# A change to a kernel

A Trainium2 kernel in raw Bass. Each change is traced through the code before it is run; then its result is given, and at the end why.

## The inputs

From the reference program:

~~~python
D_MODEL = 1024
BATCH = 1
SEQ = 1024
DEPTH = 1
CHUNK = 64
MIX_WIDTH = D_MODEL
POOL_WIDTH = MIX_WIDTH // 2
POOL_WINDOWS = (2, 4, 8, 16)
POOL_GROUPS = len(POOL_WINDOWS)
POOL_GROUP_DIM = POOL_WIDTH // POOL_GROUPS
HGRN_WIDTH = MIX_WIDTH - POOL_WIDTH
HGRN_EXPAND = 128
HGRN_HEADS = HGRN_WIDTH // HGRN_EXPAND
HGRN_DK = HGRN_EXPAND
HGRN_DV = HGRN_WIDTH // HGRN_HEADS
IN_COLS = POOL_WIDTH + 4 * HGRN_WIDTH
D_FF = 2816
CONV_WIDTH = 3
LN_EPS = 1e-5
RMS_EPS = 1e-6
ALPHA = (2.0 * DEPTH) ** 0.25
BETA = (8.0 * DEPTH) ** -0.25
_first_inputs = first_inputs
_narrow_inputs = first_inputs
MIX_WIDTH_2 = D_MODEL
ATTN_WIDTH = MIX_WIDTH_2 // 2
CONV_WIDTH_2 = MIX_WIDTH_2 - ATTN_WIDTH
HEAD_DIM = 64
N_ATTN_HEADS = ATTN_WIDTH // HEAD_DIM
N_CONV_GROUPS = CONV_WIDTH_2 // HEAD_DIM
CONV_KERNEL = 31
D_FF_2 = 4 * D_MODEL
Q_BLOCK = 128
EPS = 1e-6
IN_COLS_2 = 3 * ATTN_WIDTH + 2 * CONV_WIDTH_2 + N_ATTN_HEADS
_first_inputs_2 = second_inputs
CTX_LEN = 256
G_A = 4
def setup_inputs(seed=0):
    out = dict(first_inputs(seed))
    for name, value in second_inputs(seed + 1).items():
        if name != "x":
            out[name + "_2"] = value
    for name, value in third_inputs(seed + 2).items():
        if name != "x":
            out[name + "_3"] = value
    return out
def setup_inputs(seed=0):
    import zlib
    import numpy as np
    out = dict(_drawn_inputs(seed))
    spreads = {}
    factors = {}
    for name, (base, spread) in spreads.items():
        noise = np.random.default_rng([zlib.crc32(name.encode()), seed]).standard_normal(out[name].shape)
        drawn = base * np.exp(spread * noise) if base else spread * noise
        out[name] = __import__('jax').numpy.asarray(drawn.astype(out[name].dtype))
    for name, factor in factors.items():
        out[name] = (out[name] * factor).astype(out[name].dtype)
    return out
~~~

## The kernel

This version passes the check below. Parts that the changes do not touch are left out, as marked.

~~~python
from contextlib import ExitStack, contextmanager
import numpy as np
import concourse.bass as bass
from concourse import mybir
from concourse.alu_op_type import AluOpType as ALU
ACT = mybir.ActivationFunctionType
F32 = mybir.dt.float32
F32R = mybir.dt.float32r
AX_X = mybir.AxisListType.X
ds = bass.ds
P = 128
D = 1024
# ... lines 13 to 35 left out
    at, n = {}, 0
    for name, width in param_spec():
        at[name] = (n, width)
        n += width
    return at, n
class Core:
    def __init__(self, nc, ctx, inputs, out):
        self.nc, self.inp, self.out = nc, inputs, out
        def sb(name, shape, dt=F32):
            return ctx.enter_context(nc.sbuf_tensor(name, shape, dt))
        base = nc.sbuf_base + -nc.sbuf_base % 32
        sb("arena", [P, 51, T])
        def over(name, first, shape, dt=F32):
            return nc.alloc_sbuf_tensor_at(name, shape, dt, offset=base + first * T * 4)
        self.X = over("residual", 0, [P, KT, T])
        self.H = over("gemm_input", 8, [P, KT, T])
# ... lines 52 to 56 left out
        self.MR = over("mixer_r", 28, [P, KT, T], F32R)
        self.hidR = over("hidden_r", 16, [P, 8, T], F32R)
        self.WR = over("weights_r", 44, [P, 4, T], F32R)
        self.PW = over("pairs", 36, [P, 12, T])
        self.PWR = over("pairs_r", 36, [P, 12, T], F32R)
# ... lines 62 to 89 left out
        self.landed = [ctx.enter_context(nc.semaphore(f"slab_landed_{i}")) for i in range(4)]
        self.loads = [0] * 4
        self.retired, self.stages = [], 0
    def vec(self, name, j=0, n=1):
        at = param_columns()[0][name][0]
# ... lines 95 to 120 left out
    def load_pair(self, sp, slot, dst, name, i):
        src = self.inp[name][i * P:(i + 1) * P, :].rearrange("p (a n) -> p a n", n=T)
        sp.dma_start(dst, src).then_inc(self.landed[slot], 16)
    def follow_slabs(self, sp):
        sp.dma_start(self.PW[:, 10, :], self.inp["w_in_3"][0:P, 0:T]).then_inc(self.landed[0], 16)
    def follow_round(self, act, done):
        act.wait_ge(self.landed[0], self.follow_at + 16)
        act.activation(self.PWR[:, 11, :], self.PW[:, 10, :], ACT.Copy).then_inc(done, 1)
    def follow_split(self, dve, rounded, done):
        dve.wait_ge(rounded, 1)
        dve.tensor_tensor(self.PWR[:, 10, :], self.PW[:, 10, :], self.PWR[:, 11, :].bitcast(F32), ALU.subtract).then_inc(done, 1)
    def first_pairs(self, sp, name):
        for i in range(2):
            self.load_pair(sp, i, self.PW[:, 4 + 4 * i:8 + 4 * i:2, :], name, i)
    def load(self, sp, slot, name, i):
# ... lines 136 to 138 left out
        sp.dma_start(dst, w[ds(i * P, P), :]).then_inc(self.landed[slot], 16)
def plain_project_pe(c, pe, products, drained, loops, rhs, g0=0, tokens=T):
# ... lines 141 to 143 left out
    base = list(c.loads)
    with pe.Fori(0, loops) as i:
        for slot in range(2):
            pe.wait_ge(c.landed[slot], base[slot] + 16 + i * 16)
# ... lines 148 to 155 left out
    for slot in range(2):
        c.loads[slot] += 16 * loops
def plain_token_major_pe(c, pe, products, drained, slot, rhs, g0, tiles=NC_):
    pe.wait_ge(c.landed[slot], c.loads[slot] + 16)
# ... lines 160 to 166 left out
    c.loads[slot] += 16
def refill(c, sp, products, name, first, loops, g0=0):
    if loops > 1:
        with sp.Fori(1, loops) as i:
            for slot in range(2):
                sp.wait_ge(products, g0 + 4 * (slot + 1) - 8 + i * 8)
                c.load(sp, slot, name, first + slot + i * 2)
# ... lines 174 to 210 left out
    one = c.ones[:, 0:1].unsqueeze(2).to_broadcast(list(x.shape))
    return pool.tensor_tensor(out, x, one, ALU.mult)
class Split:
    def __init__(self, c, pool, products, w_step, w_ready, pieces=None):
        self.c, self.pool, self.products, self.w_step, self.w_ready = c, pool, products, w_step, w_ready
        self.pieces = pieces
        self.base, self.slab, self.steps, self.wholes, self.last = list(c.loads), 0, 0, 0, None
    def split(self, raw, parts, step, count=1):
        pool_round(self.c, self.pool, parts[0], raw).then_inc(self.w_step, 1)
        self.pool.wait_ge(self.w_step, step)
        self.pool.tensor_tensor(parts[1], raw, parts[0].bitcast(F32), ALU.subtract).then_inc(self.w_ready, count)
    def halves(self, loops, g0):
        c, pool = self.c, self.pool
        with pool.Fori(0, loops) as i:
            for j in range(4):
                m, at = j % 2, self.slab + j // 2
                if m == 0:
                    pool.wait_ge(c.landed[at % 2], self.base[at % 2] + 16 * (at // 2 + 1) + i * 16)
# ... lines 229 to 234 left out
        self.last = "halves"
    def half(self, g0, buf):
        c, pool, slot = self.c, self.pool, self.slab % 2
        pool.wait_ge(c.landed[slot], self.base[slot] + 16 * (self.slab // 2 + 1))
# ... lines 239 to 244 left out
        self.last = "half"
    def whole(self, g0):
        c, pool, slot = self.c, self.pool, self.slab % 2
        pool.wait_ge(c.landed[slot], self.base[slot] + 16 * (self.slab // 2 + 1))
        for x in range(2):
            if self.last == "whole" and x == 0:
                pool.wait_ge(self.pieces, self.wholes)
            elif self.last is not None:
# ... lines 253 to 258 left out
        self.last = "whole"
# ... lines 260 to 268 left out
def stream_done(c, slabs_):
    c.loads[0] += 16 * ((slabs_ + 1) // 2)
    c.loads[1] += 16 * (slabs_ // 2)
# ... lines 272 to 277 left out
def prefetch_after(c, sp, sem, value, loads):
    if type(loads) is str:
        c.first_pairs(sp, loads)
    elif callable(loads):
        loads(c, sp)
    elif loads:
        if sem is not None:
            sp.wait_ge(sem, value)
        for slot, w, i in loads:
            c.load(sp, slot, w, i)
def tile_of(buf, first=0):
    return lambda k, n: buf[:, first + k, n * HALF:(n + 1) * HALF]
def block1_project(c):
    M, H, S = c.M, c.H, c.small
# ... lines 292 to 295 left out
    with c.stage("products", "drained", "sig", "forget", "logf", "bounds", "exps", "pooled", "d_ready", "consts", "pw",
# ... lines 297 to 319 left out
        def _(act):
# ... lines 321 to 344 left out
            for g in range(4):
                for n in range(2):
                    act.wait_ge(products, PRE + 48 + 2 * g + n + 1)
                    act.activation(H[:, g, n * HALF:(n + 1) * HALF], c.PS[:, 2 * g + n, :], ACT.Identity,
# ... lines 349 to 359 left out
        def _(dve):
# ... lines 361 to 365 left out
            for n in range(2):
                dve.wait_ge(c.x_landed[n], 16)
                for k in range(KT):
                    half = slice(n * HALF, (n + 1) * HALF)
                    dve.wait_ge(hi_ready, n * KT + k + 1)
                    dve.tensor_tensor(c.XR[:, k, half], c.X[:, k, half], c.HR[:, k, half].bitcast(F32),
                                      ALU.subtract).then_inc(lo_ready, 1)
            dve.wait_ge(c.tables_landed, 64)
            dve.tensor_scalar(c.masks[:, LEVELS:, :], c.masks[:, LEVELS:, :], 1.0, 2.0 ** 100, ALU.subtract,
# ... lines 375 to 382 left out
            dve.tensor_tensor(S[:, 0:4], lb[:, 0:4], S[:, 16:20], ALU.subtract)
            dve.tensor_tensor(S[:, 4:8], lb[:, 4:8], S[:, 16:20], ALU.subtract).then_inc(bounds, 1)
# ... lines 385 to 391 left out
            for g in range(4):
# ... lines 393 to 399 left out
                then(dve.tensor_tensor(fix, fix, M[:, g, 0:16], ALU.subtract))
                then(dve.scalar_tensor_tensor(out=M[:, g, :], in0=a, scalar=1.0 / 2 ** (g + 1), in1=M[:, g, :],
                                              op0=ALU.mult, op1=ALU.subtract))
# ... lines 403 to 408 left out
            for h in range(4):
                dve.wait_ge(forget, h + 1)
                dve.tensor_scalar(H[:, 4 + h, :], M[:, 8 + h, :], -1.0, 1.0, ALU.mult, ALU.add).then_inc(forget, 1)
# ... lines 412 to 417 left out
def block1_hgrn(c, prefetch):
    M, H, PS = c.M, c.H, c.PS
# ... lines 420 to 426 left out
    with c.stage("v_ready", "d_ready", "e_ready", "w_ready", "scores_done", "masked", "o_done", "squared", "mean_done",
# ... lines 428 to 513 left out
        def _(dve):
            dve.sem_inc(o_consumed, 1)
            b = lambda h, m: M[:, ds(h + 8, 1), :].rearrange("p a (n m) -> p (a n) m", m=m)
            kk = lambda h, m: H[:, ds(h + 4, 1), :].rearrange("p a (n m) -> p (a n) m", m=m)
            qq = lambda h, m: M[:, ds(h + 4, 1), :].rearrange("p a (n m) -> p (a n) m", m=m)
            blocks = lambda a, m: a.rearrange("p (n m) -> p n m", m=m)
            def exponents(h, r):
# ... lines 521 to 525 left out
                dve.tensor_tensor(e[:, :, 0:m], ref, bv[:, :, 0:m], ALU.subtract)
                dve.tensor_tensor(e[:, :, m:2 * m], bv[:, :, m:2 * m], ref, ALU.subtract).then_inc(d_ready, 1)
# ... lines 528 to 549 left out
            def body(h, more):
# ... lines 551 to 560 left out
                dve.tensor_tensor(blocks(E[1], CH), bv[:, :, CH - 1:CH].to_broadcast([P, NC_, CH]), bv,
                                  ALU.subtract).then_inc(d_ready, 1)
# ... lines 563 to 588 left out
                dve.scalar_tensor_tensor(out=H[:, ds(h + 4, 1), :], in0=M[:, 1:2, :], scalar=c.vec("hgrn_gnorm"),
# ... lines 590 to 595 left out
class HalfNorm:
    def __init__(self, c, s, n, spec, before, prev, x_ready, banks=None, squares_in=None, carried=(), paired=0,
                 spilled=None):
# ... lines 599 to 619 left out
    def work(self, k):
        return (self.c.X if self.kind in ("x", "both") else self.c.H)[:, k, self.half]
    def hi(self, k):
        return (self.c.XR if self.kind == "next" else self.c.MR)[:, k, self.half]
# ... lines 624 to 644 left out
    def centre(self, dve, ks=range(KT)):
        if self.centred:
            if ks[0] == 0:
                self.wait(dve, "mean_done", self.mean0 + 1)
            for k in ks:
                dve.tensor_tensor(self.work(k), self.x(k), self.mean_bank, ALU.subtract).then_inc(self.s["centred"], 1)
# ... lines 651 to 662 left out
    def low(self, dve, k):
# ... lines 664 to 668 left out
        if self.lean:
            dve.scalar_tensor_tensor(out=self.c.HR[:, k, self.half], in0=self.work(k), scalar=self.b(k),
                                     in1=self.hi(k).bitcast(F32), op0=ALU.add, op1=ALU.subtract).then_inc(self.s["lo_ready"], 1)
            return
        dve.tensor_tensor(self.c.HR[:, k, self.half], self.work(k), self.hi(k).bitcast(F32),
                          ALU.subtract).then_inc(self.s["lo_ready"], 1)
# ... lines 675 to 730 left out
        self.steps, at = [], 0
# ... lines 732 to 773 left out
CHAIN_SEMS = ("split_hi", "split_ready", "mix_hi", "mix_lo", "wo_done", "wo_drained", "x_scaled", "up_done", "up_drained",
# ... lines 775 to 778 left out
def chain_stage(c, w_out, up, down, N, first, last, mix_scale=None, mix_gate=None, conv=False, bias=None, gate=None, alpha=None,
# ... lines 780 to 782 left out
    X, PS = c.X, c.PS
    base = list(c.loads)
# ... lines 785 to 787 left out
    halves = [slice(n * HALF, (n + 1) * HALF) for n in range(2)]
    two = len(first) == 2
    mix_src = mix_src or (lambda k: c.H[:, k, :])
# ... lines 791 to 804 left out
    landed_at, seen = {}, list(base)
# ... lines 806 to 810 left out
    def pair_tiles(t, slot, x):
        if slot == 3:
            return (c.M if t == "raw" else c.hidR)[:, x:4:2, :]
        return (c.PW if t == "raw" else c.PWR)[:, SLOT[slot] + x:SLOT[slot] + 4:2, :]
    def tiles_of(kind, ch):
        if kind == "down" and conv:
            b = 2 * (ch % 2)
            return c.PW[:, b, :], c.PWR[:, b, :], c.PWR[:, b + 1, :]
# ... lines 819 to 823 left out
        at = 2 * (ch % 2) + which if conv else 4 * (ch % 2) + 2 * which + m
# ... lines 825 to 834 left out
    with c.stage(*names) as (block, *sems):
# ... lines 836 to 840 left out
        (split_hi, split_ready, mix_hi, mix_lo, wo_done, wo_drained, x_scaled, up_done, up_drained, tail_kept, padded, zeroed,
         tap_done, conv_done, gelu_done, prod_done, hid_hi, hid_sq, hid_ready, down_done, down_drained) = [s.get(name) for name in CHAIN_SEMS]
        A, prev = [[], []], None
        for n in range(2):
            for spec in first:
# ... lines 846 to 848 left out
        for n in range(2):
            spread = dict(banks=(0, 0), squares_in=c.M[:, 12:16, :]) if follow is not None and n and not conv else {}
            prev = HalfNorm(c, s, n, last, A[n], prev, lambda k, n=n: (down_drained, down_at[E, n, k]), **spread)
# ... lines 852 to 856 left out
        def _(sp):
            def load_down(ch):
                if conv:
                    sp.dma_start(tiles_of("down", ch)[0], c.inp[down][ch * P:(ch + 1) * P, :]).then_inc(c.landed[2 + ch % 2], 16)
# ... lines 861 to 901 left out
            if side is not None:
                sp.wait_ge(up_done, up_at[E, 1, 1])
                sp.dma_start(c.PW[:, 8:10, :], c.ctx_norm.rearrange("p (a n) -> p a n", n=T)).then_inc(c.ctx_landed, 16)
                sp.wait_ge(c.ctx_landed, 16)
            if follow is not None and conv:
                sp.wait_ge(up_done, up_at[E - 1, 1, 1])
                c.load_pair(sp, 0, c.PW[:, 4:8:2, :], "w_in_2", 0)
                sp.wait_ge(up_done, up_at[E, 1, 1])
                c.load_pair(sp, 1, c.PW[:, 8:12:2, :], "w_in_2", 1)
# ... lines 911 to 933 left out
        def _(pe):
            def unit(out, w_lo, w_hi, n, ready=None):
                for k in range(KT):
# ... lines 937 to 939 left out
                    pe.matmul(out, w_hi[:, at], c.MR[:, k, halves[n]], start=k == 0, stop=False)
                    pe.matmul(out, w_hi[:, at], c.HR[:, k, halves[n]], start=False, stop=False)
                    mm = pe.matmul(out, w_lo[:, at], c.MR[:, k, halves[n]], start=False, stop=k == KT - 1)
# ... lines 943 to 1097 left out
        def _(act):
            def round_mix_pair(m):
                if m % 2 == 0:
                    act.wait_ge(c.landed[m // 2], landed_at["mix", m // 2])
                src, _, hi = mix_tiles(m)
                act.activation(hi, src, ACT.Copy).then_inc(split_hi, 1)
            def round_mix(n, ks):
                for k in ks:
                    act.activation(c.MR[:, k, halves[n]], mix_src(k)[:, halves[n]], ACT.Copy).then_inc(mix_hi, 1)
            def round_slab(kind, ch):
                slot = ch % 2 if kind == "up" else down_slot[ch]
                act.wait_ge(c.landed[slot], landed_at[kind, ch])
# ... lines 1110 to 1147 left out
            if lead is not None:
# ... lines 1149 to 1154 left out
                round_mix(1, range(3, 4))
            else:
                round_mix_pair(0)
                round_mix(0, range(0, 4))
                round_mix_pair(1)
                round_mix(0, range(4, 8))
                round_mix_pair(2)
                round_mix_pair(3)
                round_mix(1, range(8))
# ... lines 1164 to 1330 left out
        def _(dve):
            def split_mix_pair(m):
                dve.wait_ge(split_hi, split_at["mix", m])
                src, lo, hi = mix_tiles(m)
                dve.tensor_tensor(lo, src, hi.bitcast(F32), ALU.subtract).then_inc(split_ready, 1)
            def split_mix(n, ks):
                for k in ks:
                    dve.wait_ge(mix_hi, 8 * n + k + 1 if lead is None else 1)
                    dve.tensor_tensor(c.HR[:, k, halves[n]], mix_src(k)[:, halves[n]], c.MR[:, k, halves[n]].bitcast(F32),
                                      ALU.subtract).then_inc(mix_lo, 1)
            def split_slab(kind, ch):
                dve.wait_ge(split_hi, split_at[kind, ch])
                src, lo, hi = tiles_of(kind, ch)
                dve.tensor_tensor(lo, src, hi.bitcast(F32), ALU.subtract).then_inc(split_ready, 1)
# ... lines 1345 to 1362 left out
            def low_hidden(ch, n, m):
                dve.wait_ge(hid_hi if conv else hid_sq, hid_at[ch, n, m])
                dve.tensor_tensor(hid(1, ch, n, m), mixed[n][:, m, :], hid(0, ch, n, m).bitcast(F32),
                                  ALU.subtract).then_inc(hid_ready, 1)
# ... lines 1367 to 1411 left out
            if lead is not None:
# ... lines 1413 to 1418 left out
                split_mix(1, range(3, 4))
            else:
                split_mix_pair(0)
                split_mix(0, range(0, 4))
                split_mix_pair(1)
                split_mix(0, range(4, 8))
# ... lines 1425 to 1427 left out
                split_mix(1, range(0, 8))
# ... lines 1429 to 1526 left out
            for ch in range(2, E - 1 if conv else E):
# ... lines 1528 to 1542 left out
                else:
# ... lines 1544 to 1556 left out
                    if side is not None and ch == 2:
                        dve.wait_ge(s["ctx_mean"], 1)
                        mean = PS[:, 0, 0:CTX].unsqueeze(1).to_broadcast([P, KT, CTX])
                        dve.tensor_tensor(side.x, side.x, mean, ALU.subtract).then_inc(s["ctx_centred"], 1)
# ... lines 1561 to 1650 left out
    c.loads[:] = seen
def block2_project(c, final, norm):
    M, H, PS, TAPS = c.M, c.H, c.PS, 31
# ... lines 1654 to 1657 left out
    base = list(c.loads)
    halves = [slice(n * HALF, (n + 1) * HALF) for n in range(2)]
# ... lines 1660 to 1669 left out
    with c.stage("products", "drained", "split_hi", "split_ready", "u_ready", "taps", "row_step", "padded", "spilled_0",
# ... lines 1671 to 1678 left out
        def tiles(i):
            if i == 2:
                return M[:, 12:16:2, :], c.MR[:, 0:4:2, :], c.MR[:, 1:4:2, :]
            at, n = 4 + 4 * slot[i], 1 if i == GATE else 2
            return (c.PW[:, at:at + 2 * n:2, :], c.PWR[:, at:at + 2 * n:2, :], c.PWR[:, at + 1:at + 2 * n:2, :])
        @block.sync
        def _(sp):
# ... lines 1686 to 1688 left out
            for i in range(3, SLABS):
                sp.wait_ge(products, last_of[i - 3 if i < 5 else i - 2])
                if i == GATE:
                    sp.dma_start(tiles(i)[0], c.inp["w_in_2"][i * P:(i + 1) * P, 0:T].unsqueeze(1)).then_inc(c.landed[slot[i]], 16)
# ... lines 1693 to 1702 left out
            for x, landed in enumerate((q_landed, k_landed)):
                sp.wait_ge(drained, unit_at[5 + 2 * x, 0, 1])
                for y in (0, 64):
                    sp.dma_start(M[y:y + 64, 4 + x, :], M[0:64, 8 + 4 * x, :]).then_inc(landed, 16)
                sp.wait_ge(landed, 32)
        @block.gpsimd
        def _(pool):
# ... lines 1710 to 1729 left out
            then(pool.tensor_copy(c.PWR[64:68, 2, :], c.max_in))
# ... lines 1731 to 1733 left out
            then(pool.tensor_copy(c.PWR[64:68, 3, :], c.logit_rows))
            pool.wait_ge(q_landed, 32)
            pool.tensor_copy(c.PWR[0:64, 2, :], M[0:64, 4, :]).then_inc(operands, 1)
# ... lines 1737 to 1782 left out
        def _(act):
            def round_slab(i):
                act.wait_ge(c.landed[slot[i]], base[slot[i]] + 16 * in_slot[i])
# ... lines 1786 to 1845 left out
        def _(dve):
            def split_slab(i):
                dve.wait_ge(split_hi, i + 1)
                src, lo, hi = tiles(i)
                dve.tensor_tensor(lo, src, hi.bitcast(F32), ALU.subtract).then_inc(split_ready, 1)
# ... lines 1851 to 1855 left out
            def conv(k, first, last):
                out = M[:, k, :]
                for j in range(first, last):
# ... lines 1859 to 1893 left out
            dve.scalar_tensor_tensor(out=z, in0=z, scalar=0.0, in1=l, op0=ALU.min, op1=ALU.subtract).then_inc(row_step, 1)
# ... lines 1895 to 1900 left out
            dve.scalar_tensor_tensor(out=c.rows[32:40, 0:T].bitcast(F32R), in0=l, scalar=-8.0, in1=c.rows[0:8, 0:T], op0=ALU.mult,
                                     op1=ALU.subtract).then_inc(row_step, 1)
# ... lines 1903 to 1910 left out
    for i in range(SLABS):
        c.loads[slot[i]] += 16
def block2_mix(c, prefetch):
    M, H, PS, S = c.M, c.H, c.PS, c.small
    halves = [slice(n * HALF, (n + 1) * HALF) for n in range(2)]
    V = M[:, 16:20, :].rearrange("p a (b n) -> p (a b) n", n=HALF)
    sets = [c.PWR[:, 0:4, :], c.hidR[:, 4:8, :], c.XR[:, 0:4, :]]
    raw_of = lambda h: c.X[:, 6 - 2 * (h % 2):8 - 2 * (h % 2), :] if h else M[:, 4:6, :]
    below = c.PWR[:, 8, :]
# ... lines 1920 to 1923 left out
    P_T = [half_tile(c.PW[:, at, :], n) for at in (7, 9) for n in range(2)]
    rstd = half_tile(spare[:, 2, :], 0)
    sq = [[half_tile(c.PW[:, 11, :], n) for n in range(2)], [half_tile(spare[:, 2, :], 1)] * 2]
# ... lines 1927 to 1929 left out
    ln_sq = [half_tile(H[:, at, :], n) for at in (2, 3) for n in range(2)]
    ln_rstd = [half_tile(c.PW[:, 6, :], n) for n in range(2)]
    pw_sq, pw_rstd = [half_tile(c.PW[:, 10, :], n) for n in range(2)]
    pw_out = lambda i: H[:, 4 + i // 2, halves[i % 2]]
# ... lines 1934 to 1938 left out
        at = 12 * (h % 2) + (8 + i - 4 if part else i)
        return S[:, at:at + 1]
    def max_columns(h, first):
        at = 12 * (h % 2) + first
# ... lines 1943 to 1954 left out
                row_items += [("turn", h + 1, 1)]
    row_at = {what: i for i, what in enumerate(row_items)}
    scores_at = counted([what for what in row_items if what[0] == "scores"])
    unit_of = lambda h, g: 2 * h + g
    rows_bank = lambda what: PS[:, 4 + row_at[what] % 2, :]
    keys_bank = lambda idx: PS[:, (6, 7, 0)[idx % 3], :]
    out_bank = lambda u: PS[:, 1 + u % 2, :]
    MISC = PS[:, 3, :]
    pw_head = {1: (0, 1), 2: (2,), 3: (3, 4), 4: (5,), 5: (6, 7)}
    misc = []
    for h in range(8):
        if h % 2 == 0 and h:
            if h - 1 in pw_head:
                misc += [("var_pw", pw_head[h - 1][1])]
            misc += [("var", h // 2 - 1, 1)]
            misc += [("pw", i) for i in pw_head.get(h, ())]
            misc += [("var_pw", i) for i in pw_head.get(h, ())]
        elif h % 2:
            if h in pw_head:
                misc += [("pw", pw_head[h][0]), ("var_pw", pw_head[h][0])]
            misc += [("var", h // 2, 0)]
            if h in pw_head:
# ... lines 1977 to 1982 stand in the diff
                 "log_done", "rstd_ready", "attn_done", "mean_done", "centred", "ln_squared",
                 "ln_used", "ln_log", "ln_rstd_ready", "ln_scaled", "gated", "biased", "pw_squared", "pw_log", "pw_ready",
                 "pw_written", "pw_landed", "x_back", "mix_hi", "mix_lo", "weight_hi", "weight_lo") as (
            block, ones_set, raw_landed_0, raw_landed_1, logits_landed, from_act, from_dve,
# ... lines 1987 to 1993 stand in the diff
            if h:
                eng.wait_ge(raw_landed[h % 2], 64 * ((h + 1) // 2))
        def set_free(eng, h):
            if h >= 3:
                eng.wait_ge(keys_done, 12 * (h - 2))
        @block.sync
        def _(sp):
            def operands(h):
                p, part = h // 2, slice(64 * (h % 2), 64 * (h % 2) + 64)
                if h >= 3:
                    for done in (from_act, from_dve):
                        sp.wait_ge(done, 2 * h - 2)
                    sp.wait_ge(from_pool, 2 * h - 5)
                for x in range(2):
                    for y in (0, 64):
                        sp.dma_start(raw_of(h)[y:y + 64, x, :], M[part, 8 + 4 * x + p, :]).then_inc(raw_landed[h % 2], 16)
            def logits(h):
                if h >= 2:
                    sp.wait_ge(from_pool, 2 * h - 2)
                for x in range(2):
                    sp.dma_start(logit_rows[x:x + 1, :], c.rows[32 * x + h:32 * x + h + 1, 0:T]).then_inc(logits_landed, 16)
            def maxima(h, g):
                u = unit_of(h, g)
                sp.wait_ge(max_lo, u + 1)
                if h:
                    sp.wait_ge(max_placed, u - 1)
                for x in range(2):
                    sp.dma_start(max_in[2 + x:3 + x, halves[g]], max_rows[u % 2][:, x, :].bitcast(F32)).then_inc(max_landed[g], 16)
# ... lines 2022 to 2024 left out
            maxima(0, 0)
            maxima(0, 1)
            sp.dma_start(c.W[:, 0, :], c.inp["w_pw_2"]).then_inc(pw_landed, 16)
            operands(3)
            for h in range(8):
                if h < 6:
                    logits(h + 2)
                if h < 7:
                    maxima(h + 1, 0)
                    maxima(h + 1, 1)
                if h < 4:
                    operands(h + 4)
                if h == 6:
# ... lines 2038 to 2040 left out
                    sp.wait_ge(pw_written, 8)
# ... lines 2042 to 2047 left out
        def _(pool):
            def take_values(h):
                e = h % 2
                if h >= 2:
                    pool.wait_ge(pv_done, 12 * (h - 1))
                pool.tensor_copy(values[e][:, :, 64 * e:64 * e + 64], V[:, :, 64 * h:64 * h + 64]).then_inc(values_ready, 1)
            def operands(h):
                a, b, a2, c2 = [sets[h % 3][:, x, :] for x in range(4)]
                set_free(pool, h)
                raw_ready(pool, h)
                pool.tensor_copy(a2[0:64, :], raw_of(h)[0:64, 0, :]).then_inc(from_pool, 1)
                pool.wait_ge(from_pool, 2 * h - 1)
                pool.wait_ge(logits_landed, 32 * h)
                pool.tensor_copy(c2[64:68, :], logit_rows).then_inc(from_pool, 1)
                pool.wait_ge(from_pool, 2 * h)
            def maxima(h, g):
                u = unit_of(h, g)
                pool.wait_ge(max_landed[g], 32 * (h + 1))
                pool.tensor_copy(sets[h % 3][64:68, 2, halves[g]], max_in[:, halves[g]]).then_inc(max_placed, 1)
                pool.wait_ge(max_placed, u + 1)
            ones = c.ones[64:68, :].unsqueeze(1).to_broadcast([4, NC_, P])
            pool.tensor_copy(sets[2][64:68, 2, :].rearrange("p (a n) -> p a n", n=P), ones).then_inc(ones_set, 1)
            pool.wait_ge(ones_set, 1)
            operands(1)
            take_values(0)
            pool.wait_ge(values_ready, 1)
            maxima(0, 0)
# ... lines 2075 to 2099 stand in the diff
                i = row_at[what]
                if i >= 2:
                    kind, h, x = row_items[i - 2]
                    if kind == "scores":
                        pe.wait_ge(maxed, scores_at["scores", h, x])
                    else:
                        pe.wait_ge(max_lo, unit_of(h, x) + 1)
            def scores(h, x):
                i, part, k0, k1 = keys[x]
                a, b, a2, c2 = [sets[h % 3][:, y, :] for y in range(4)]
                if x == 0:
                    for done in (from_act, from_dve):
                        pe.wait_ge(done, 2 * h + 2)
                    if h:
                        pe.wait_ge(from_pool, 2 * h)
                row_free(("scores", h, x))
                out, qs, w = rows_bank(("scores", h, x)), slice(i * P, (i + 1) * P), k1 - k0
                pe.matmul(out[:, 0:w], a[:, qs], b[:, k0:k1], start=True, stop=False, skip_group_check=True)
                if k1 == (i + 1) * P:
                    pe.matmul(out[:, w - P:w], ident, mask_rows, start=False, stop=False, skip_group_check=True)
                pe.matmul(out[:, 0:w], a2[0:66, qs], c2[0:66, k0:k1], start=False, stop=True,
                          skip_group_check=True).then_inc(scores_done, 1)
            def turn(h, g):
# ... lines 2123 to 2143 left out
            def outputs(idx):
                h, (g, b) = idx // 12, steps[idx % 12]
                u = unit_of(h, g)
                if b == 0:
                    pe.wait_ge(values_ready, h + 1)
# ... lines 2149 to 2204 left out
            for h in range(8):
                for t in range(12):
# ... lines 2207 to 2214 left out
                        if t == 9:
                            turn(h + 1, 1)
                    if h == 0:
                        if 1 <= t < 5:
                            ln_variance(0, t - 1)
                        elif 6 <= t < 10:
                            ln_variance(1, t - 6)
                    if h % 2 == 0 and h:
                        if t == 1 and h - 1 in pw_head:
                            pointwise_variance(pw_head[h - 1][1])
                        if t == 3:
                            variance(h // 2 - 1, 1)
                        if h in pw_head:
                            if 5 <= t < 9:
                                pointwise(pw_head[h][0], (t - 5,))
                            if t == 11:
                                pointwise_variance(pw_head[h][0])
                    elif h % 2:
                        if h in pw_head:
                            if 1 <= t < 5:
                                pointwise(pw_head[h][0], (t - 1,))
                            if t == 6:
                                pointwise_variance(pw_head[h][0])
                            if t >= 10:
                                pointwise(pw_head[h][1], (2 * t - 20, 2 * t - 19))
                        if t == 8:
                            variance(h // 2, 0)
                    outputs(idx)
        @block.scalar
        def _(act):
            def operand(h, x):
                if x == 0:
                    set_free(act, h)
                    raw_ready(act, h)
                    if h:
                        act.wait_ge(from_dve, 2 * h - 1)
                    act.activation(below, raw_of(h)[:, 0, :], ACT.Copy, scale=c.upper).then_inc(from_act, 1)
                else:
                    if h == 1:
                        act.wait_ge(from_dve, 2)
                    act.activation(sets[h % 3][:, 1, :], raw_of(h)[:, 1, :], ACT.Copy).then_inc(from_act, 1)
            def maxima(h, g):
                u = unit_of(h, g)
                act.wait_ge(turn_done, u + 1)
                if h:
                    act.wait_ge(max_landed[g], 32 * h)
                act.activation(max_rows[u % 2][:, 0, :], rows_bank(("turn", h, g))[0:4, 0:P], ACT.Copy,
                               scale=-1.0).then_inc(max_hi, 1)
            def exps(idx):
                g, b = steps[idx % 12]
                w = (g + 1) * HALF - max(b * P, g * HALF)
# ... lines 2266 to 2277 left out
            def root(p, g):
                at = var_at["var", p, g]
                act.wait_ge(misc_done, misc_at["var", p, g])
                if at > 1:
                    act.wait_ge(attn_done, at - 1)
# ... lines 2283 to 2290 left out
            def pointwise_root(i):
                act.wait_ge(misc_done, misc_at["var_pw", i])
                if i:
                    act.wait_ge(pw_written, i)
# ... lines 2295 to 2314 left out
            maxima(0, 0)
            operand(1, 0)
            operand(1, 1)
            maxima(0, 1)
            for h in range(8):
# ... lines 2320 to 2323 left out
                for t in range(12):
# ... lines 2325 to 2338 left out
                    if h < 7:
                        if h < 6 and t in (2, 3):
                            operand(h + 2, t - 2)
                        if t == 6:
                            maxima(h + 1, 0)
                        if t == 9:
                            maxima(h + 1, 1)
                    if h % 2 == 0 and h:
                        if h - 1 in pw_head:
                            if t == 0:
                                bias(pw_head[h - 1][1])
                            if t == 2:
                                pointwise_root(pw_head[h - 1][1])
                        if t == 4:
                            root(h // 2 - 1, 1)
                        if h in pw_head:
                            if t == 9:
                                bias(pw_head[h][0])
                    elif h % 2:
                        if t == 0 and h - 1 in pw_head:
                            pointwise_root(pw_head[h - 1][0])
                        if h in pw_head:
                            if t == 5:
                                bias(pw_head[h][0])
                            if t == 7:
                                pointwise_root(pw_head[h][0])
                        if t == 9:
                            root(h // 2, 0)
        @block.vector
        def _(dve):
            def operand(h, x):
                if x == 0:
                    set_free(dve, h)
                    dve.wait_ge(from_act, 2 * h + 1)
                    dve.tensor_tensor(sets[h % 3][:, 0, :], raw_of(h)[:, 0, :], below.bitcast(F32), ALU.subtract).then_inc(from_dve, 1)
                else:
                    dve.wait_ge(from_act, 2 * h + 2)
                    dve.tensor_tensor(sets[h % 3][0:64, 3, :], raw_of(h)[0:64, 1, :], sets[h % 3][0:64, 1, :].bitcast(F32),
                                      ALU.subtract).then_inc(from_dve, 1)
            def maximum(h, x):
                i, part, k0, k1 = keys[x]
                dve.wait_ge(scores_done, scores_at["scores", h, x])
                dve.reduce_max(max_column(h, i, part), rows_bank(("scores", h, x))[:, 0:k1 - k0], AX_X).then_inc(maxed, 1)
            def join(h):
                dve.wait_ge(maxed, scores_at["scores", h, 11])
                dve.tensor_tensor(max_columns(h, 4), max_columns(h, 4), max_columns(h, 8), ALU.max).then_inc(joined, 1)
            def maxima_low(h, g):
                u = unit_of(h, g)
                dve.wait_ge(max_hi, u + 1)
                dve.scalar_tensor_tensor(out=max_rows[u % 2][:, 1, :], in0=rows_bank(("turn", h, g))[0:4, 0:P], scalar=-1.0,
                                         in1=max_rows[u % 2][:, 0, :].bitcast(F32), op0=ALU.mult,
                                         op1=ALU.subtract).then_inc(max_lo, 1)
            def copy_out(u):
# ... lines 2392 to 2394 left out
                dve.tensor_copy(H[part, h // 2, halves[g]], out_bank(u)[part, :]).then_inc(o_copied, 1)
            def finish(p, g):
                dve.wait_ge(rstd_ready, var_at["var", p, g])
                dve.wait_ge(o_copied, unit_of(2 * p + 1, g) + 1)
                dve.scalar_tensor_tensor(out=H[:, p, halves[g]], in0=H[:, p, halves[g]], scalar=c.vec("attn_out_g_2", p),
                                         in1=rstd, op0=ALU.mult, op1=ALU.mult).then_inc(attn_done, 1)
            def pointwise_finish(i):
                dve.wait_ge(pw_ready, i + 1)
                dve.scalar_tensor_tensor(out=pw_out(i), in0=pw_out(i), scalar=c.vec("conv_out_g_2", i // 2), in1=pw_rstd,
                                         op0=ALU.mult, op1=ALU.mult).then_inc(pw_written, 1)
            def split_mix(i):
                n, k = early_ones[i]
                dve.wait_ge(mix_hi, i + 1)
                dve.tensor_tensor(c.HR[:, k, halves[n]], H[:, k, halves[n]], c.MR[:, k, halves[n]].bitcast(F32),
                                  ALU.subtract).then_inc(mix_lo, 1)
            def ln_centre(n):
                dve.wait_ge(mean_done, n + 1)
                for k in range(4):
                    dve.tensor_tensor(M[:, k, halves[n]], M[:, k, halves[n]], PS[:, 3 - n, :], ALU.subtract).then_inc(centred, 1)
# ... lines 2414 to 2430 left out
            for h in range(8):
                for t in range(12):
                    if h < 7:
                        for x in chunks_at(h, t):
                            maximum(h + 1, x)
                        if t == 6:
                            maxima_low(h + 1, 0)
                        if t == 7:
                            join(h + 1)
                        if t == 9:
                            maxima_low(h + 1, 1)
                    if h == 0 and t in (7, 11):
                        ln_scale(t // 4 - 1)
                    if h < 6 and t in (4, 5):
                        operand(h + 2, t - 4)
                    if t == 2 and h:
                        copy_out(2 * h - 1)
                    if t == 6:
                        copy_out(2 * h)
                    if h % 2 == 0 and h:
                        if t == 3 and h - 1 in pw_head:
                            pointwise_finish(pw_head[h - 1][1])
                        if t == 5:
                            finish(h // 2 - 1, 1)
                    elif h % 2:
                        if t == 1 and h - 1 in pw_head:
                            pointwise_finish(pw_head[h - 1][0])
                        if t == 8 and h in pw_head:
# ... lines 2459 to 2471 stand in the diff
        self.c, self.s = c, None
        self.half = slice(HALF, T)
        self.out, self.var = c.PS[:, 2, :], c.PS[:, 3, :]
        self.rstd = c.norm_tiles[1][:, 2, 0:HALF]
        self.sq = [c.PW[:, 11, self.half], c.norm_tiles[1][:, 2, self.half]]
    def square(self, act):
        act.activation(self.sq[1], self.out, ACT.Square).then_inc(self.s["tail_act"], 1)
    def copy_out(self, dve):
        dve.wait_ge(self.s["tail_act"], 1)
        dve.tensor_copy(self.c.H[64:128, 3, self.half], self.out[64:128, :]).then_inc(self.s["tail_dve"], 1)
    def variance(self, pe):
        pe.wait_ge(self.s["tail_act"], 1)
        pe.matmul(self.var, self.c.mean_of[0], self.sq[0], start=True, stop=False)
        pe.matmul(self.var, self.c.mean_of[1], self.sq[1], start=False, stop=True).then_inc(self.s["tail_var"], 1)
    def root(self, act):
        act.wait_ge(self.s["tail_var"], 1)
        act.activation(self.rstd, self.var, ACT.Ln).then_inc(self.s["tail_act"], 1)
        act.wait_ge(self.s["tail_act"], 2)
        act.activation(self.rstd, self.rstd, ACT.Exp, scale=-0.5).then_inc(self.s["tail_act"], 1)
    def finish(self, dve):
        dve.wait_ge(self.s["tail_act"], 3)
        dve.wait_ge(self.s["tail_dve"], 1)
        out = self.c.H[:, 3, self.half]
# ... lines 2495 to 2509 left out
def block3_mixer(c, prefetch, final, norm):
    M, H, PS, S, rows = c.M, c.H, c.PS, c.small, c.rows
    base = list(c.loads)
    halves = [slice(n * HALF, (n + 1) * HALF) for n in range(2)]
# ... lines 2514 to 2523 left out
    kt = c.PW[:, 8:10, :].rearrange("p a (c n) -> p (a c) n", n=256)
    kt_ctx = c.PW[:, 10, 0:512].rearrange("p (c n) -> p c n", n=256)
    sel2 = c.PW[0:ROWS, 10, 512:1024].rearrange("p (j n) -> p j n", n=P)
    kw = [c.PW[:, 10, 512 + 256 * d:768 + 256 * d] for d in range(2)]
    wt = [c.PW[:, 11, 512 * d:512 * d + 512].rearrange("p (h n) -> p h n", n=P) for d in range(2)]
    N = flat(c.PW[:, 8:10, :]).rearrange("p (k n) -> p k n", n=CTX)
# ... lines 2530 to 2537 left out
    last = spare[:, 2, :]
    state = [last[:, 516:774].rearrange("p (a n) -> p a n", n=129),
             c.T[:, 2, 512:770].rearrange("p (a n) -> p a n", n=129)]
    den = [last[:, 774 + 16 * d:790 + 16 * d] for d in range(2)]
    mean, var = last[:, 0:32], last[:, 32:64]
    conv_out = [spare[:, 1, :], last]
    vals7 = flat(M[:, 16:20, :])[:, 0:7 * 516].rearrange("p (t h n) -> p t h n", h=4, n=129)
    def vals(t):
        return vals7[:, t, :, :] if t < 7 else last[:, 0:516].rearrange("p (h n) -> p h n", n=129)
# ... lines 2547 to 2562 left out
    def tiles(name):
# ... lines 2564 to 2569 left out
        at, n = {"gate": (10, 1), "o2": (4, 1), "o3": (6, 1), "u1": (8, 2)}.get(name, (4, 2))
        return c.PW[:, at:at + 2 * n:2, :], c.PWR[:, at:at + 2 * n:2, :], c.PWR[:, at + 1:at + 2 * n:2, :]
# ... lines 2572 to 2597 left out
    with c.stage(*norm_names, "spilled", "sel_landed", "rows_out", "gb_landed_0", "gb_landed_1", "wq_landed_0", "wq_landed_1", "tables_landed",
# ... lines 2599 to 2619 left out
        def _(sp):
            def load(name):
                sp.dma_start(tiles(name)[0], source(name)).then_inc(c.landed[in_slot[name][0]], 16)
# ... lines 2623 to 2677 left out
            if prefetch:
                c.load_pair(sp, 0, c.PW[:, 4:8:2, :], prefetch, 0)
            sp.wait_ge(products, done_at["u1", 1, 1])
            sp.dma_start(c.X[:, :, :], c.spill).then_inc(x_back, 16)
            if prefetch:
                c.load_pair(sp, 1, c.PW[:, 8:12:2, :], prefetch, 1)
            sp.wait_ge(x_back, 16)
        @block.gpsimd
        def _(pool):
# ... lines 2687 to 2706 left out
            for w in late:
                pool.wait_ge(split_hi, split_at[w])
                src, lo, hi = tiles(w)
                pool.tensor_tensor(lo, src, hi.bitcast(F32), ALU.subtract).then_inc(pool_lo, 1)
# ... lines 2711 to 2931 left out
        def _(act):
            def round_slab(w):
                slot, n = in_slot[w]
                act.wait_ge(c.landed[slot], base[slot] + 16 * n)
# ... lines 2936 to 3082 left out
        def _(dve):
            def split_slab(w):
                dve.wait_ge(split_hi, split_at[w])
                src, lo, hi = tiles(w)
                dve.tensor_tensor(lo, src, hi.bitcast(F32), ALU.subtract).then_inc(split_ready, 1)
            def m_steps(first, end):
                n = 4 * first
                for step in range(first, end):
# ... lines 3091 to 3173 left out
            def normal_v(t):
                dve.tensor_scalar(v[:, t, :], v[:, t, :], aggr[:, t, 0:1], rstd[:, t:t + 1], ALU.subtract,
# ... lines 3176 to 3192 left out
            dve.tensor_tensor(N_lo, N, N_hi.bitcast(F32), ALU.subtract).then_inc(ctx_ready, 1)
            F1.scale_low(dve, 2)
            dve.wait_ge(l_step, 2)
            dve.scalar_tensor_tensor(out=r_l, in0=r_l, scalar=-1.0, in1=r_w, op0=ALU.mult, op1=ALU.subtract).then_inc(lf, 1)
# ... lines 3197 to 3203 left out
            dve.tensor_tensor(r_g, rows[0:ROWS, :], r_b, ALU.subtract).then_inc(g_ready, 1)
# ... lines 3205 to 3286 left out
            dve.tensor_tensor(h_groups, h_groups, bc(mean), ALU.subtract).then_inc(n_step, 1)
# ... lines 3288 to 3294 left out
            for g in range(8):
                dve.wait_ge(turned, g + 1)
                dve.scalar_tensor_tensor(out=H[:, 4 + g // 2, halves[g % 2]], in0=PS[:, (7, 6, 0, 1)[(SECOND + g) % 4], :],
                                         scalar=c.vec("hn_g_3", g // 2), in1=M[:, 8 + g // 2, halves[g % 2]], op0=ALU.mult,
                                         op1=ALU.mult).then_inc(written, 1)
    for slot, n in enumerate((6, 4, 2, 1)):
        c.loads[slot] += 16 * n
def build(nc, inputs, out, blocks=(1, 2, 3), upto=99):
    with ExitStack() as ctx:
        c = Core(nc, ctx, inputs, out)
        c.rms_eps = ctx.enter_context(nc.sbuf_tensor("rms_eps", [P, 1], F32))
        c.ln_eps = ctx.enter_context(nc.sbuf_tensor("ln_eps", [P, 1], F32))
        c.ln_eps_a = ctx.enter_context(nc.sbuf_tensor("ln_eps_a", [P, 1], F32))
# ... lines 3308 to 3311 left out
        stored = [ctx.enter_context(nc.semaphore(f"stored_{i}")) for i in range(4)]
# ... lines 3313 to 3337 left out
        X, H, XR, HR = [tile_of(b) for b in (c.X, c.H, c.XR, c.HR)]
        g = lambda name: lambda k: c.vec(name, k)
        ones_d, ln_eps, rms_eps = c.ones_d[:, :], c.ln_eps[:, :], c.rms_eps[:, :]
        ada = lambda first, of=0: lambda k: c.ada[:, 2 * (first + k) + of:2 * (first + k) + of + 1]
# ... lines 3342 to 3345 left out
        plan = [
            (1, lambda f: block1_project(c)),
            (1, lambda f: block1_hgrn(c, f("w_out"))),
            (1, lambda f: chain_stage(c, "w_out", "w_up", "w_down", 22, conv=True, mix_scale=ALPHA, alpha=ALPHA,
                                      first=[dict(kind="both", g=g("ln1_g"), b=g("ln1_b"), eps=ln_eps)],
                                      last=final_1, follow=norm_2)),
            (2, lambda f: block2_project(c, final_1, norm_2)),
            (2, lambda f: block2_mix(c, f("w_out_2"))),
            (2, lambda f: chain_stage(c, "w_out_2", "w_up_2", "w_down_2", 16, mix_scale=1.0,
                                      first=[dict(kind="split", centre=False, g=g("norm_ffn_g_2"), eps=rms_eps)],
                                      last=final_2,
                                      side=ContextSide(c), follow=norm_3, lead=AttentionTail(c))),
            (3, lambda f: block3_mixer(c, f("w_out_3"), final_2, norm_3)),
            (3, lambda f: chain_stage(c, "w_out_3", "w1_3", "w2_3", 16, mix_gate=ada(16), bias="b1_3", gate=ada(40),
                                      x_affine=(ALPHA, lambda k: c.gate_bias[:, k:k + 1]),
                                      mix_src=lambda k: c.M[:, 4 + k, :] if k < 4 else c.H[:, k, :],
                                      first=[dict(kind="x", g=g("ln1_g_3"), b=g("ln1_b_3"), eps=c.ln_eps_a[:, :]),
                                             dict(kind="split", g=ada(32), b=ada(24), eps=ln_eps)],
                                      last=dict(kind="x", g=g("ln2_g_3"), b=g("ln2_b_3"), eps=ln_eps), store=stored)),
        ]
        todo = [s for b, s in plan if b in blocks][:upto]
        for n, s in enumerate(todo):
            s(lambda loads, n=n: loads if n + 1 < len(todo) else ())
# ... lines 3369 to 3447 left out
~~~

## The check

Each version is built for the chip and then run in the instruction-level simulator with its race detector on. The run must end, and the outputs must be finite and agree with the reference within bounds. A version can fail by a data race, a semaphore race, a deadlock, NaN or inf, wrong values, a read of memory that it has not written, or a refusal by the build. The simulator fills memory that was never written with NaN and refuses most reads of bytes that still belong to an earlier tile. The race detector takes semaphore waits and drains, with what follows from them, as order. Queue order serves between TensorE's matmuls and transposes, except in the row-tile case below; on another engine it does not order a compute instruction's write after an earlier compute instruction's read, whatever the distance. It also counts as data races, when nothing orders them, two engines on one PSUM bank and 32-partition quadrant, reads included; two matmuls from different row tiles of one tiling mode into one bank and quadrant; and two Pool instructions in which different Q7 cores both read or both write the same 16 partitions, the cores being counted from each operand's start partition. A wait on an engine's compute instruction covers its earlier compute instructions. Most reads of SBUF or PSUM bytes last written under another tensor's name are refused, padding included.

## Change 1, to the kernel above

~~~diff
--- before.py
+++ after.py
@@ -1977,6 +1977,7 @@
                 misc += [("pw", pw_head[h][1])]
     misc_at = counted(misc)
     var_at = counted([what for what in misc if what[0] == "var"])
+    SPLIT_AT = [(), (0, 1), (2,), (3,), (4, 5), (6,), (7,), (8, 9), (10,), (), (11, 12), (13, 14)]
     with c.stage("ones_set", "raw_landed_0", "raw_landed_1", "logits_landed", "from_act", "from_dve",
                  "from_pool", "max_landed_0", "max_landed_1", "max_placed", "scores_done", "maxed", "joined", "turn_done", "max_hi", "max_lo",
                  "keys_done", "exp_done", "pv_done", "values_ready", "squared", "o_copied", "misc_done", "misc_free",
@@ -1987,7 +1988,7 @@
             from_pool, max_landed_0, max_landed_1, max_placed, scores_done, maxed, joined, turn_done, max_hi, max_lo, keys_done, exp_done,
             pv_done, values_ready, squared, o_copied, misc_done, misc_free, log_done, rstd_ready, attn_done, mean_done, centred, ln_squared, ln_used, ln_log, ln_rstd_ready, ln_scaled, gated, biased,
             pw_squared, pw_log, pw_ready, pw_written, pw_landed, x_back, mix_hi, mix_lo, weight_hi, weight_lo):
-        early_ones = [(n, k) for n in range(2) for k in (4, 5, 6, 7, 0, 1, 2)] + [(0, 3)]
+        early_ones = [(n, k) for n in range(2) for k in (4, 5, 6, 7)] + [(n, k) for n in range(2) for k in (0, 1, 2)] + [(0, 3)]
         raw_landed = [raw_landed_0, raw_landed_1]
         max_landed = [max_landed_0, max_landed_1]
         def raw_ready(eng, h):
@@ -2075,25 +2076,29 @@
             take_values(1)
             pool.wait_ge(values_ready, 2)
             maxima(0, 1)
-            for h in range(8):
-                if 0 < h < 7:
+            def round_mix(first, last):
+                for n, k in early_ones[first:last]:
+                    if (n, k) == (0, 4):
+                        pool.wait_ge(pw_written, 8)
+                    if k < 4:
+                        pool.wait_ge(attn_done, 7 if k == 3 else 6)
+                    pool.tensor_copy(c.MR[:, k, halves[n]], H[:, k, halves[n]]).then_inc(mix_hi, 1)
+            for h in range(7):
+                if h:
                     take_values(h + 1)
                     pool.wait_ge(values_ready, h + 2)
                 if h < 6:
                     operands(h + 2)
-                if h < 7:
-                    maxima(h + 1, 0)
-                    maxima(h + 1, 1)
-            pool.wait_ge(values_ready, 8)
-            for n, k in early_ones:
-                if (n, k) == (0, 4):
-                    pool.wait_ge(pw_written, 8)
-                if k < 4:
-                    pool.wait_ge(attn_done, 7 if k == 3 else 6)
-                pool.tensor_copy(c.MR[:, k, halves[n]], H[:, k, halves[n]]).then_inc(mix_hi, 1)
-                if (n, k) == (0, 2):
-                    pool.wait_ge(c.landed[0], c.loads[0] + 16)
-                    pool.tensor_copy(c.PWR[:, 5, :], c.PW[:, 4, :]).then_inc(weight_hi, 1)
+                if h == 6:
+                    round_mix(0, 4)
+                maxima(h + 1, 0)
+                if h == 6:
+                    round_mix(4, 6)
+                maxima(h + 1, 1)
+            round_mix(6, 11)
+            pool.wait_ge(c.landed[0], c.loads[0] + 16)
+            pool.tensor_copy(c.PWR[:, 5, :], c.PW[:, 4, :]).then_inc(weight_hi, 1)
+            round_mix(11, 15)
         @block.tensor
         def _(pe):
             def row_free(what):
@@ -2459,13 +2464,13 @@
                             pointwise_finish(pw_head[h][0])
                         if t == 10:
                             finish(h // 2, 0)
-                    if h == 7 and t == 10:
-                        for i in range(7):
+                    if h == 7:
+                        for i in SPLIT_AT[t]:
                             split_mix(i)
-                        dve.wait_ge(weight_hi, 1)
-                        dve.tensor_tensor(c.PWR[:, 4, :], c.PW[:, 4, :], c.PWR[:, 5, :].bitcast(F32), ALU.subtract).then_inc(weight_lo, 1)
-                        for i in range(7, 15):
-                            split_mix(i)
+                        if t == 9:
+                            dve.wait_ge(weight_hi, 1)
+                            dve.tensor_tensor(c.PWR[:, 4, :], c.PW[:, 4, :], c.PWR[:, 5, :].bitcast(F32),
+                                              ALU.subtract).then_inc(weight_lo, 1)
 TAIL_SEMS = ("tail_act", "tail_var", "tail_dve")
 class AttentionTail:
     def __init__(self, c):
~~~

### Trace

1. The hunks, in order.
- Hunk 1 adds `SPLIT_AT`, a list indexed by `t` (12 entries) of indices 0 to 14 into `early_ones`.
- Hunk 2 reorders `early_ones`. Indices 0-3 are (0,4..7), 4-7 are (1,4..7), 8-10 are (0,0..2), 11-13 are (1,0..2), and 14 is (0,3).
- Hunk 3 (Pool) wraps the copies `H` to `c.MR` in `round_mix`. Copies 0-3 go before `maxima(7, 0)`, 4-5 before `maxima(7, 1)`, and 6-10 after the loop. Then come the `c.PWR[:, 5, :]` copy and copies 11-14. `pool.wait_ge(values_ready, 8)` after the loop is dropped. Semaphores touched: `values_ready`, `pw_written`, `attn_done`, `mix_hi`, `weight_hi`, `c.landed[0]`.
- Hunk 4 (DVE) spreads `split_mix(i)` over `t` of `h == 7` and moves the `c.PWR[:, 4, :]` subtract to `t == 9`.

2. Loop rewrite on Pool. The old loop ran `take_values(h + 1)` for h = 1..6, `operands` for h < 6 and `maxima` for h < 7. `range(7)` with `if h:` gives the same calls. The dropped wait is repeated at h = 6 by `pool.wait_ge(values_ready, h + 2)`, which is 8.

3. Counts. `round_mix` covers 0-4, 4-6, 6-11 and 11-15, so 15 increments of `mix_hi` in index order. `SPLIT_AT` holds 0..14 once each, ascending. `split_mix(i)` waits `mix_hi >= i + 1` and reads `early_ones[i]`, the tile Pool wrote as copy i. The indices agree.

4. Can the earlier `pool.wait_ge(pw_written, 8)` block `maxima(7, 0)` for ever?
- `pointwise_finish(i)` gives increment i + 1. With `pw_head[5] = (6, 7)`, i = 7 is finished on DVE at h = 6, t = 3 (`pointwise_finish(pw_head[h - 1][1])`).
- Its chain is ACT `bias(7)` at h = 6, t = 0, PE `pointwise_variance(7)` at t = 1, and ACT `pointwise_root(7)` at t = 2.
- These belong to head 6 and need from Pool at most `take_values(7)`, `operands(7)` (h = 5) and the maxima of head 6, all issued before `round_mix(0, 4)`.
- `max_placed` for head 7 is used by `sp.wait_ge(max_placed, u - 1)`: 13 for u = 14 and 14 for u = 15. Both are reached before Pool's `maxima(7, 0)`, which makes 15.

No cycle arises here.

5. Later Pool waits against DVE order.
- `attn_done` reaches 6 at `finish(2, 1)`, DVE h = 6, t = 5. It reaches 7 at `finish(3, 0)`, DVE h = 7, t = 10.
- Copy 14 waits for 7, and `split_mix(14)` sits at t = 11, after that `finish`.
- Splits 8-13 need only 6, which is long past.
- Splits 0-5 at t = 1..4 need copies issued before `maxima(7, 1)`, and splits 6-7 need that call done. It waits `max_landed[1] >= 256`, fed by `maxima_low(7, 1)` at DVE h = 6, t = 9.

All these producers precede the waits on DVE.

6. The `weight_hi` wait, now at t = 9, ahead of `finish(3, 0)`.
- Pool increments it after copies 6-10 (needing `attn_done >= 6`) and `c.landed[0] >= c.loads[0] + 16`.
- `prefetch` is the string `"w_out_2"`, and `prefetch_after` then calls `c.first_pairs(sp, loads)` with no wait of its own.
- The SP lines around `if h == 6:` (2038-2047) are partly left out, so not all of what precedes that load is printed.
- In the old order, Pool's weight copy needed only `attn_done >= 6` as well.

The printed lines show no cycle.

7. What do the early `c.MR` writes overlay?
- `MR` starts at arena tile 28, so `MR[:, k]` is tile 28 + k, and k = 4..7 gives tiles 32-35.
- `hidR` starts at tile 16. In `pair_tiles`, `(c.M if t == "raw" else c.hidR)[:, x:4:2, :]` uses one index for both, which fits `M` starting at 16. The definition of `M` is left out.
- Block 2's `tiles(2)` reads raw `M[:, 12:16:2]` and splits into `c.MR[:, 0:4:2]` and `c.MR[:, 1:4:2]`. That is the in-place pattern of the `PW`/`PWR` pair below it, so `M[12]` is `MR[0]`, tile 28.
- Hence `V = M[:, 16:20, :]` is tiles 32-35, the same bytes as `MR[:, 4:8]`.

8. Who reads `V`? `take_values(h)` on Pool: `pool.tensor_copy(values[e][...], V[:, :, 64 * h:64 * h + 64])`. The last is `take_values(7)` at h = 6, followed at once by `pool.wait_ge(values_ready, 8)`. At h = 6 `operands` is skipped and `round_mix(0, 4)` follows. The write after read on Pool needs a wait, since queue order does not give it, and this wait supplies it.

9. `MR[:, 0:3]` and `MR[:, 3]` are `M[12:16]`, read by the SP DMA `M[part, 8 + 4 * x + p, :]`. The last is `operands(7)` at SP h = 3. Pool's `operands(7)` waits `raw_landed[1] >= 64 * 4 = 256` through `raw_ready`, which covers all odd heads, and `operands(6)` waits `raw_landed[0] >= 192`. Both lie before any `round_mix`.

10. Sources in `H`.
- `H[:, 4:8]` is written by `pointwise_finish` as `pw_out(i)`. The single wait `pw_written >= 8` at (0,4) is still the first copy and covers both halves.
- `H[:, p, half g]` for p < 3 is final at `attn_done >= 6`, and (0,3) at 7.

Every Pool read is behind its writer.

11. Early `c.HR` writes by DVE.
- `HR` overlays `H`: `HalfNorm.low` writes `HR` from `work(k)`, which is `H`. `split_mix` is therefore in place.
- Prior readers of that tile include Pool's copy, covered by `mix_hi >= i + 1`, and ACT's pointwise squares, which precede `pw_ready` and so `pointwise_finish`.
- DVE's own `finish` and `pointwise_finish` writes reach `split_mix` through `attn_done` or `pw_written`, then Pool, then `mix_hi`.
- `copy_out(14)` at t = 6 and `finish(3, 0)` touch `H[:, 3]`, which is split only at t = 11 behind `attn_done >= 7`.

The tiles are disjoint until then.

12. Pool neighbours.
- The `round_mix` copies use all 128 partitions from partition 0, and copies 0-3 have no wait between them, nor have copies 4-5. Each writes a different tile, and each core serves its own 16 partitions.
- `maxima(7, g)` follows them and writes `sets[1][64:68, 2, ...]`, which is `hidR` tile 22, from `max_in`. These are different tiles from 32-35 and `H`.
- Its output starts at partition 64, so core 0 counts as writing partitions 64-67. The copies just before write partitions 64-79 with core 4.
- Between them stands only `pool.wait_ge(max_landed[g], 32 * (h + 1))`, with 256 for h = 7. That follows SP's waits on `max_lo` and `max_placed`, and no link of that chain waits on `mix_hi` at this point.
- The old code always had `values_ready` or `from_pool` waits ahead of `maxima`, for example `take_values(1)`, `pool.wait_ge(values_ready, 2)`, `maxima(0, 1)`. There `take_values` and `maxima` touch unrelated tiles, and the wait serves only this core rule.

Copy 3 and `maxima(7, 0)` are two Pool instructions in which different cores write the same 16 partitions with nothing ordering them.

13. The same holds for copy 5 and `maxima(7, 1)`. `max_landed[1]` follows `maxima_low(7, 1)` at DVE h = 6, before any `split_mix`. The reverse direction is closed by `pool.wait_ge(max_placed, u + 1)`.

14. The weight subtract writes `c.PWR[:, 4, :]` behind `weight_hi`, with unchanged operands.

15. Weighing. No deadlock follows from the printed lines, and the aliasing of `V` is closed by `values_ready >= 8`. The missing order between the `round_mix` copies and the partition-64 write in `maxima(7, 0)` is present on every schedule. The forecast is a data race between Pool cores.

Verdict before the run: it fails with a data race (chance of passing: 14 in 100).

### Result

The version failed with a data race.

~~~text
RaceCondition: Serialization hazard (Pool instruction with Q7 core 6 reading SBUF partitions 96-111 then Pool instruction with Q7 core 0 reading SBUF partitions 96-111): the earlier instruction is Pool instruction #141 and engine Pool is only synchronized with Pool instructions through #137 when the current instruction issues; two Q7 cores both reading, or both writing, the same 16 SBUF partitions at the same time can corrupt data and hang the Pool engine (seen on trn2 hardware). Make the Pool engine wait for the earlier instruction's completion before it issues the current one.
Earlier instruction:
I-12039 :  PL TensorCopy out=[dt.float32r@mixer_r_56_set+7168:[[8192, 128], [1, 512]]] in=[dt.float32@gemm_input_50_set+7168:[[8192, 128], [1, 512]]]  update:S[mix_hi_6]++1
Current instruction:
I-12041 :  PL TensorCopy wait:S[max_landed_0_6]>=256 out=[dt.float32r@hidden_r_57_set+530432:[[8192, 4], [1, 512]]] in=[dt.float32@rows_set+122880:[[1280, 4], [1, 512]]]  update:S[max_placed_6]++1
~~~

## Trying a fix

Step 12 found this: `mixer_r` +7168 is copy 3, (0, 7), and the `max_landed_0` wait for 256 is `maxima(7, 0)`. The message names the reads: element 122880 over 1280 puts `max_in` on partition 96, read by core 0, while copy 3 reads it with core 6. Step 13 names the twin.

~~~diff
--- before.py
+++ after.py
@@ -2084,4 +2084,5 @@
                         pool.wait_ge(attn_done, 7 if k == 3 else 6)
                     pool.tensor_copy(c.MR[:, k, halves[n]], H[:, k, halves[n]]).then_inc(mix_hi, 1)
+                pool.wait_ge(mix_hi, last)
             for h in range(7):
                 if h:
~~~

`round_mix(0, 4)` now ends with a wait for `mix_hi` 4 and `round_mix(4, 6)` with one for 6, so every copy is complete before either `maxima` uses partitions 64 or 96 with core 0. The counts equal the increments issued, so Pool cannot block on itself. The remaining risk is a fault hidden so far: an unprinted user of the tiles written early, or an SP wait before the weight load that needs `finish(3, 0)`. Passing is more likely. Chance of passing: 80 in 100.

The patched version passed the check.

The run confirms that the waits for 4 and 6 close the core overlap; the patched version was not run on a chip. The "every copy" of the try means copies 0-3 before `maxima(7, 0)` and copies 0-5 before `maxima(7, 1)`; copies 6-14 come after both. The patch cures the fault and keeps the early copies, giving up the overlap of those copies with `maxima(7, g)`. As `round_mix` ends with the wait, it also waits for 11 and 15, where no printed line needs it: the weight copy starts at partition 0 too. No run tested any wait alone.

## Why change 1 failed

The rule comes from the check: different Q7 cores may not both read, or both write, the same 16 partitions unordered, even on different tiles. In the original kernel these copies came after the last `maxima` and its `max_placed` wait.

The message says such overlap can corrupt data and hang Pool on trn2. The Trainium skill, GPSIMD Engine Reference, confirms that consecutive Pool instructions are no barrier between cores.

The trace in hindsight. Step 12 decided it. It argued the write side (partitions 64-79), which the check's rule also counts. The message reports the read side at 96-111, which depends on the left-out definition of `max_in`.

Step 12 is false in "always had `values_ready` or `from_pool` waits ahead of `maxima`": in the old loop each `maxima(h + 1, 1)` followed only `pool.wait_ge(max_placed, u + 1)` of the call before.

Step 13's second pair is closed in the patched version by the wait for `mix_hi >= 6`.

Step 11 is also false in "`work(k)`, which is `H`": `work` returns `c.X` for the kinds `"x"` and `"both"`, so this does not show that `HR` overlays `H`.

Steps 6, 7 and 11 rested on left-out lines (the SP prefetch, the placement of `M` and `HR`). The patched version keeps those accesses, and no fault was reported there.

To carry over. When a Pool instruction is moved near another whose operands start at a different partition, count the Q7 cores from each operand's start, inputs against inputs and outputs against outputs. Where different cores meet on the same 16 partitions, check that a wait or a drain, directly or through a chain, covers the earlier instruction's completion, even when the tiles are unrelated. A wait on a later Pool compute instruction covers the earlier compute instructions too.
